# Conformer-style block: feed-forwards, windowed sink attention, gated convolution, split-precision matmuls

A Trainium2 kernel in raw Bass, and a series of changes to it. Each change is traced through the code, then its result is given.

Weights stream through a ring of four slots: SP loads `raw`, ACT copies it to `w_hi`, DVE writes the remainder to `w_lo`, and PE sums three products per block with `mm3`. `next_slot(n, ...)` prepares slot n + 4, so after it `s_hi` or `s_lo` stands at n + RING + 1; `load` waits on `s_lo`, and PE products wait on `s_lo` and `s_evac`. In `qkv` (slots 68 to 79) the PE permutes each biased chunk into `bank[6]` or `bank[7]`, and the DVE's `rotate` reads it there. `attention` runs 16 steps of scores, maxima, exponentials, normalisation, transposes into `bank[6]` and `bank[7]`, and value products; the output projection from slot WO = 80 starts within the last two of these steps. All order between engines comes from counting semaphores.

## The inputs

The reference program's inputs, by name, type and shape:

~~~text
x: float32 [1, 512, 1024]
norm_pre: float32 [2, 3, 1024]
norm_post: float32 [2, 3, 1024]
w_ffn_in: float32 [2, 2, 1024, 5632]
w_ffn_out: float32 [2, 2, 2816, 1024]
attn_w_qkv: float32 [1, 1024, 1536]
attn_b_qkv: float32 [1, 1536]
attn_w_o: float32 [1, 1024, 1024]
attn_b_o: float32 [1, 1024]
attn_sinks: float32 [1, 16]
conv_w_pw1: float32 [1, 1024, 2048]
conv_b_pw1: float32 [1, 2048]
conv_w_dw: float32 [1, 31, 1024]
conv_b_dw: float32 [1, 1024]
conv_ln_g: float32 [1, 1024]
conv_ln_b: float32 [1, 1024]
conv_w_pw2: float32 [1, 1024, 1024]
conv_b_pw2: float32 [1, 1024]
~~~

## The kernel

This version passes the check below. Parts that the changes do not touch are left out, as marked.

~~~python
from contextlib import ExitStack
import numpy as np
import concourse.bass as bass
from concourse import mybir
F32 = mybir.dt.float32
F32R = mybir.dt.float32r
BF16 = mybir.dt.bfloat16
ALU = mybir.AluOpType
ACT = mybir.ActivationFunctionType
AX = mybir.AxisListType
P = 128
D = 1024
T = 512
KD = D // P
FF = 2816
KF = FF // P
FFN_GROUPS = (8, 8, 6)
HEADS, KV, HD = 16, 4, 64
GROUP = HEADS // KV
ROT, THETA = HD // 4, 500000.0
NB = T // P
CW = 31
RING = 4
BLK = 8
SLOT = BLK * P
EPS, LN_EPS = 1e-6, 1e-5
PH = 4
NT = T // PH
GC = P // PH
GROUPS = P // GC
SHIFTS = (CW - 2 + PH) // PH + 1
PAD = SHIFTS - 1
TAPS = SHIFTS * PH
EARLY = 4
SUBS = 6
HALF_WEIGHT = (0, 2, 3, 5)
FFN_SLOTS = 2 * KF + KD * len(FFN_GROUPS)
QKV_SLOTS, DOWN_SLOTS, PW1_SLOTS = 12, KD, 2 * KD
FFN0 = 0
QKV = FFN0 + FFN_SLOTS
WO = QKV + QKV_SLOTS
FFN1 = WO + DOWN_SLOTS
FFN2 = FFN1 + FFN_SLOTS
PW1 = FFN2 + FFN_SLOTS
PW2 = PW1 + PW1_SLOTS
FFN3 = PW2 + DOWN_SLOTS
SLOTS = FFN3 + FFN_SLOTS
# ... lines 48 to 53 left out
N_COLS = _at
def head_of(cp, b, cc):
    c = 2 * cp + cc
    return (2 * (c // GROUP) + b) * GROUP + c % GROUP
def build_program(nc, stream, xT, cols_in, rope_c, rope_s, perm_in, ident_in, ident_b_in, mask_in, taps_in, conv_in,
                  u_dram, z_dram, outT):
    ctx = ExitStack()
    with ctx:
        def sb(name, shape, dt=F32):
            return ctx.enter_context(nc.sbuf_tensor(name, shape, dt))
        def sem(name):
            return ctx.enter_context(nc.semaphore(name))
# ... lines 66 to 71 left out
        G, U = sb("gate_tmp", [P, 2, T]), sb("up_tmp", [P, 2, T])
# ... lines 73 to 83 left out
        V = sb("V", [P, NB + 1, KV * HD])
# ... lines 85 to 111 left out
        bank = [ctx.enter_context(nc.psum_tensor(f"bank{i}", [P, T], F32)) for i in range(8)]
        STAT, BCAST = bank[4], bank[5]
# ... lines 114 to 130 left out
        s_dve = sem("vector_chain")
        s_qb, s_perm, s_rope = sem("qk_biased"), sem("qk_permuted"), sem("qk_rotated")
        s_v = sem("v_ready")
        s_qk, s_m, s_exp, s_p = sem("scores_ready"), sem("max_ready"), sem("exp_done"), sem("probs_ready")
        s_t, s_ta, s_tb = sem("probs_transposed"), sem("probT_prev"), sem("probT_own")
        s_pv, s_ohi, s_o = sem("pv_done"), sem("o_hi_ready"), sem("o_ready")
# ... lines 137 to 149 left out
        def col(name, i):
            return cols[:, COLS[name] + i:COLS[name] + i + 1]
        def blk(ring, s, k, width=P):
            return ring[:, s, k * width:(k + 1) * width]
# ... lines 154 to 156 left out
            def first_slots(half, done):
                at = slice(half * SLOT // 2, (half + 1) * SLOT // 2)
                for s in range(RING):
                    sp.dma_start(raw[:, s, at], stream[s, :, at]).then_inc(done[s], 16)
            def x_chunks(k0, k1):
                for k in range(k0, k1):
                    sp.dma_start(h[:, k, :], xT[k * P:(k + 1) * P, :]).then_inc(s_h0[k], 16)
# ... lines 164 to 169 left out
            def load(n, s):
                sp.wait_ge(s_lo, n + (1 - RING))
                sp.dma_start(raw[:, s, :], stream[bass.ds(n, 1), :, :].rearrange("a p n -> p (a n)")
                             ).then_inc(s_raw[s], 16)
            def loads(turn0, turn1):
                with sp.Fori(turn0, turn1) as i:
                    for s in range(RING):
                        load(RING * i + s, s)
            def by_groups(dram, j):
                return dram[j, :, :].rearrange("(g c) (q n) -> (c q) g n", g=GROUPS, q=PH)
            def load_taps(j):
                if j >= 2:
                    sp.wait_ge(s_mat, GROUPS * (j - 1))
                sp.dma_start(taps[:, j % 2, :, :, :].rearrange("p g m q -> p (g m q)"), taps_in[j, :, :]
                             ).then_inc(s_taps[j % 2], 16)
            def store_u(j):
                sp.wait_ge(s_u, j + 1)
                sp.dma_start(u_dram[j, :, :], u[j % 2]).then_inc(s_ud[j % 2], 16)
            def load_groups(j):
                sp.wait_ge(s_ud[j % 2], 16 * (j // 2 + 1))
                if j >= 2:
                    sp.wait_ge(s_cv, GROUPS * (j - 1))
                sp.dma_start(ug[:, j % 2, :, PAD:], by_groups(u_dram, j)).then_inc(s_ug[j % 2], 16)
            def store_z(j):
                sp.wait_ge(s_zc, j + 1)
                sp.dma_start(by_groups(z_dram, j), zg[j % 4]).then_inc(s_zd[j % 4], 16)
            def load_y(j):
                sp.wait_ge(s_zd[j % 4], 16 * (j // 4 + 1))
                sp.dma_start(y[:, j, :], z_dram[j, :, :]).then_inc(s_y[j], 16)
# ... lines 199 to 243 left out
        CONSTS = 7 * 16
        @block.tensor
        def _(pe):
            def mm3(out, lw, lx, first, last):
                nc.tensor.matmul(out, lw[0], lx[0], start=first, stop=False)
                nc.tensor.matmul(out, lw[0], lx[1], start=False, stop=False)
                return nc.tensor.matmul(out, lw[1], lx[0], start=False, stop=last)
            def x_block(s, k, last=KD - 1):
                return mm3(bank[s][:, :], (blk(w_hi, s, k), blk(w_lo, s, k)), (x_hi[:, k, :], x_lo[:, k, :]),
                           k == 0, k == last)
            def keep_warm(count):
                for _ in range(count):
                    nc.tensor.matmul(bank[7][:, :], ident_b[:, :], mask[:, 0, :], start=True, stop=True)
            def add_columns(src, first, last):
                for t in range(NB):
                    ins = nc.tensor.matmul(STAT[:, t:t + 1], src[:, t * P:(t + 1) * P], ones[:, 0:1],
                                           start=(first and t == 0), stop=last, skip_group_check=True)
                return ins
            def broadcast():
                return nc.tensor.matmul(BCAST[:, :], ones[:, :], sq[:, 0, :],
                                        start=True, stop=True)
# ... lines 265 to 296 left out
                def spread():
                    pe.wait_ge(s_diag, 2 * sub + 1)
                    if sub:
                        pe.wait_ge(s_h, KD * sub)
                    broadcast().then_inc(s_bc, 1)
                four_slots(n0, KD, lambda k: (s_xhi, KD * sub + k + 1), lambda k: (s_x, KD * sub + k + 1),
                           columns, spread)
            def body(n, s):
                pe.wait_ge(s_lo, n + 1)
                pe.wait_ge(s_evac, n + (1 - RING))
                for k in range(KD):
                    last = x_block(s, k)
                last.then_inc(s_mm, 1)
            def bodies(n0, count):
                with pe.Fori(0, count // RING) as i:
                    for s in range(RING):
                        body(RING * i + (n0 + s), s)
# ... lines 314 to 325 left out
            def post_stat(sub):
# ... lines 327 to 330 left out
                add_columns(ss, True, False)
                keep_warm(5)
                pe.wait_ge(s_fsq, KD * (sub + 1))
                add_columns(sq[:, 1, :], False, True).then_inc(s_stat, 1)
                keep_warm(5)
                pe.wait_ge(s_diag, 2 * sub + 2)
                pe.wait_ge(s_rpre, sub + 1)
                broadcast().then_inc(s_bc, 1)
                if sub < SUBS - 1:
                    keep_warm(10)
            def ffn(n0, index, sub):
                n, q = n0, KF * index
# ... lines 343 to 352 left out
                post_stat(sub)
            def qkv(n0, sub):
                first_body(n0, sub)
                pe.wait_ge(s_const, CONSTS)
                def permute(c):
                    pe.wait_ge(s_qb, c + 1)
                    if c >= 2:
                        pe.wait_ge(s_rope, c - 1)
                    src = kT[:, c, P:P + T] if c < 2 else qT[:, c - 2, :]
                    nc.tensor.matmul(bank[6 + c % 2][:, :], perm[:, :], src, start=True, stop=True
                                     ).then_inc(s_perm, 1)
                after = {4: (0, 1), 5: (2, 3), 6: (4, 5), 7: (6,), 8: (7,), 9: (8,)}
                for c in range(RING, 10):
                    body(n0 + c, c % RING)
                    for j in after[c]:
                        permute(j)
                for half in range(2):
                    n, s = n0 + 10 + half, 2 + half
                    pe.wait_ge(s_lo, n + 1)
                    for t in (2, 3, 0, 1):
                        if half == 0:
                            pe.wait_ge(s_evac, n0 + {2: 7, 3: 8, 0: 9, 1: 10}[t])
                        for kk in range(4):
                            k = 4 * half + kk
                            w = blk(w_hi, s, kk, 2 * P), blk(w_lo, s, kk, 2 * P)
                            tok = slice(t * P, (t + 1) * P)
                            last = mm3(bank[t][:, 0:2 * P], (x_hi[:, k, tok], x_lo[:, k, tok]), w,
                                       k == 0, k == KD - 1)
                    last.then_inc(s_mm, 1)
                    if half == 0:
                        permute(9)
                        scores(0)
            def scores(t):
                n, cp = divmod(t, 4)
                if t < 4:
                    pe.wait_ge(s_rope, 2 + 2 * (cp + 1))
                if t == 0:
                    pe.wait_ge(s_zeros, 2)
                    pe.wait_ge(s_rpre, 2)
                if t == 1:
                    pe.wait_ge(s_evac, QKV + QKV_SLOTS)
                if t >= 2:
                    pe.wait_ge(s_exp, t - 1)
                for b in range(2):
                    out = bank[(4, 0)[t % 2] + b]
                    nc.tensor.matmul(out[:, :], ident_b[:, :], mask[:, min(n, 1), :], start=True, stop=False)
                    for cc in range(2):
                        c, half = 2 * cp + cc, slice(b * HD, (b + 1) * HD)
                        last = nc.tensor.matmul(out[:, cc * 2 * P:(cc + 1) * 2 * P],
                                                qT[half, c, n * P:(n + 1) * P],
                                                kT[half, c // GROUP, n * P:(n + 2) * P],
                                                start=False, stop=(cc == 1))
                last.then_inc(s_qk, 1)
            def attention():
                def transposes(t):
                    if t:
                        pe.wait_ge(s_ta, t)
                        pe.wait_ge(s_tb, t)
                    if t in (1, steps - 2):
                        keep_warm(5)
                    pe.wait_ge(s_p, t + 1)
                    for kb in range(2):
                        for j in range(4):
                            last = nc.tensor.transpose(bank[6 + kb][:, j * P:(j + 1) * P],
                                                       prob[t % 2][:, j, kb * P:(kb + 1) * P], ident[:, :])
                    last.then_inc(s_t, 1)
                def values(t):
                    n, cp = divmod(t, 4)
                    kc = cp // 2
                    pe.wait_ge(s_ta, t + 1)
                    pe.wait_ge(s_tb, t + 1)
                    if t == 0:
                        pe.wait_ge(s_v, 2)
                    if t >= 2:
                        pe.wait_ge(s_o, t - 1)
                    for b in range(2):
                        for kb in range(2):
                            kv = 2 * kc + b
                            last = nc.tensor.matmul(bank[2 + t % 2][b * HD:(b + 1) * HD, 0:2 * P],
                                                    V[:, n + kb, kv * HD:(kv + 1) * HD],
                                                    probT[t % 2][:, kb, b * 2 * P:(b + 1) * 2 * P],
                                                    start=(kb == 0), stop=(kb == 1))
                    last.then_inc(s_pv, 1)
                def out_product(k0, k1):
                    for k in range(k0, k1):
                        if k == 0:
                            pe.wait_ge(s_exp, steps)
                        if k % 2 == 0:
                            pe.wait_ge(s_o, steps - 4 + k // 2 + 1)
                        for s in range(2):
                            if k == 0:
                                pe.wait_ge(s_lo, WO + s + 1)
                            last = mm3(bank[s][:, :], (blk(w_hi, s, k), blk(w_lo, s, k)),
                                       (a_hi[:, k, :], a_lo[:, k, :]), k == 0, k == KD - 1)
                            if k == KD - 1:
                                last.then_inc(s_mm, 1)
                def whole_product(n, s):
                    pe.wait_ge(s_lo, n + 1)
                    pe.wait_ge(s_evac, n + (1 - RING))
                    for k in range(KD):
                        last = mm3(bank[s][:, :], (blk(w_hi, s, k), blk(w_lo, s, k)),
                                   (a_hi[:, k, :], a_lo[:, k, :]), k == 0, k == KD - 1)
                    last.then_inc(s_mm, 1)
                steps = 4 * NB
                pe.wait_ge(s_rope, 10)
                keep_warm(6)
                transposes(0)
                scores(1)
                scores(2)
                for t in range(1, steps):
                    if t + 2 < steps:
                        scores(t + 2)
                    values(t - 1)
                    transposes(t)
                    if t == steps - 2:
                        out_product(0, 2)
                    if t == steps - 1:
                        out_product(2, 4)
                values(steps - 1)
                out_product(4, KD)
                for s in (2, 3):
                    whole_product(WO + s, s)
                with pe.Fori(1, KD // RING) as i:
                    for s in range(RING):
                        whole_product(RING * i + (WO + s), s)
            def convolution(n0, sub):
                def convolve(j):
                    pe.wait_ge(s_ug[j % 2], 16 * (j // 2 + 1))
                    if j == 0:
                        pe.wait_ge(s_zeros, 4)
                    if j >= 2:
                        pe.wait_ge(s_zg, j - 1)
                    for g in range(GROUPS):
                        pe.wait_ge(s_mat, GROUPS * j + g + 1)
                        for m in range(SHIFTS):
                            last = nc.tensor.matmul(bank[6 + j % 2][:, g * NT:(g + 1) * NT],
                                                    mats[g][:, m, :, :].rearrange("p c q -> p (c q)"),
                                                    ug[:, j % 2, g, m:m + NT], start=(m == 0), stop=(m == PAD))
                        last.then_inc(s_cv, 1)
                def sum_groups(out, src, first, last):
                    for g in range(GROUPS):
                        ins = nc.tensor.matmul(out[:, 0:NT], same_q, src[:, g, :], start=(first and g == 0),
                                               stop=(last and g == GROUPS - 1))
                    return ins
                def sum_early():
                    pe.wait_ge(s_rpre, sub + 1)
                    for j in range(EARLY):
                        pe.wait_ge(s_zg, j + 1)
                        last = sum_groups(BCAST, zg[j], j == 0, j == EARLY - 1)
                    last.then_inc(s_m0mm, 1)
                def sum_rest(j):
                    pe.wait_ge(s_zc, j + 1)
                    sum_groups(BCAST, zg[j % 4], j == EARLY, j == KD - 1).then_inc(s_dlmm, 1)
                def sum_squares(j):
                    if j == 0:
                        pe.wait_ge(s_root, 2 * sub + 1)
                    pe.wait_ge(s_zsq, j + 1)
                    sum_groups(STAT, zsq[j % 3], j == 0, j == KD - 1).then_inc(s_sqmm, 1)
                first_body(n0, sub)
                for j in range(2, KD - 2):
                    body(n0 + 2 * j, 2 * j % RING)
# ... lines 514 to 534 left out
            def layer_norm():
                keep_warm(3)
                pe.wait_ge(s_dldiag, 1)
                nc.tensor.matmul(bank[6][:, :], ones[:, :], dl_diag, start=True, stop=True).then_inc(s_lbc, 1)
# ... lines 539 to 562 left out
        def _(act):
            def next_slot(n, s, turn):
                act.wait_ge(s_raw[s], 16 * turn + 32)
                act.wait_ge(s_mm, n + 1)
                nc.scalar.activation(w_hi[:, s, :], raw[:, s, :], ACT.Copy).then_inc(s_hi, 1)
            def x_chunk(sub, k):
                nc.scalar.activation(x_hi[:, k, :], h[:, k, :], ACT.Copy, scale=col("pre", sub * KD + k)
                                     ).then_inc(s_xhi, 1)
                nc.scalar.activation(f[:, k, :], h[:, k, :], ACT.Square).then_inc(s_hsq, 1)
# ... lines 572 to 577 left out
            def keep_r_pre(sub):
                act.wait_ge(s_bc, 2 * sub + 1)
                nc.scalar.activation(r_pre[:, :], BCAST[:, :], ACT.Copy).then_inc(s_rpre, 1)
            def sqrt_table():
                nc.scalar.activation(tiny[:, 0:1], eps[:, 0:1], ACT.Sqrt)
            def pair_steps(n, s, turn, q, chunk, first=False):
                if not first:
                    next_slot(n, s, turn)
                act.wait_ge(s_evac, n + 1)
                g = G[:, (s // 2) % 2, :]
                nc.scalar.activation(g, g, ACT.Silu).then_inc(s_act, 1)
                act.wait_ge(s_prod, q + 1)
                nc.scalar.activation(a_hi[:, chunk, :], U[:, (s // 2) % 2, :], ACT.Copy).then_inc(s_ahi, 1)
                next_slot(n + 1, s + 1, turn)
            def down(n0, last_of=None):
                if last_of is None:
                    with act.Fori(0, KD // RING) as i:
                        for s in range(RING):
                            next_slot(RING * i + (n0 + s), s, i + n0 // RING)
                    return
                sqrt_table()
                for m in range(KD):
                    n, s = n0 + m, m % RING
                    if n + RING < SLOTS and m < KD - 1:
                        next_slot(n, s, n // RING)
                    act.wait_ge(s_evac, n + 1)
                    if m >= 3:
                        act.wait_ge(s_facc, (KD - 2) * last_of + m - 2)
                    nc.scalar.activation(ss[:, :] if m == 0 else sq[:, m % 2, :], f[:, m, :], ACT.Square
                                         ).then_inc(s_fsq, 1)
            def boundary(sub, n0):
                root_of(2 * sub + 2)
                if sub == SUBS - 1:
                    return
                next_slot(n0 - 1, RING - 1, n0 // RING - 1)
                for k in range(KD):
                    act.wait_ge(s_h, KD * sub + k + 1)
                    x_chunk(sub + 1, k)
                root_of(2 * sub + 3)
                next_slot(n0, 0, n0 // RING)
                keep_r_pre(sub + 1)
            def ffn(n0, index, sub):
                n, q = n0, KF * index
                for g, chunks in enumerate(FFN_GROUPS):
                    if g == 0:
                        for p in range(2):
                            pair_steps(n + 2 * p, 2 * p, n // RING, q + p, p, first=(p == 0))
                    with act.Fori(1 if g == 0 else 0, 2 * chunks // RING) as i:
                        for p in range(2):
                            pair_steps(RING * i + (n + 2 * p), 2 * p, i + n // RING, 2 * i + (q + p),
                                       bass.ds(2 * i + p, 1))
                    n += 2 * chunks
                    down(n, sub if g == len(FFN_GROUPS) - 1 else None)
                    n += KD
                    q += chunks
                boundary(sub, n0 + FFN_SLOTS)
            def qkv(n0):
                for c in range(QKV_SLOTS):
                    n, s = n0 + c, c % RING
                    if 1 <= c < RING:
                        next_slot(n, s, n // RING)
                    if 1 <= c <= 10:
                        act.wait_ge(s_evac, n)
                        dst = kT[:, c - 1, P:P + T] if c <= 2 else qT[:, c - 3, :]
                        nc.scalar.activation(dst, G[:, (c - 1) % 2, :], ACT.Identity, bias=col("b_qk", c - 1)
                                             ).then_inc(s_qb, 1)
                    if c == QKV_SLOTS - 1:
                        exps(0)
                    if c >= RING:
                        next_slot(n, s, n // RING)
            def exps(t):
                act.wait_ge(s_m, t + 1)
                if t >= 2:
                    act.wait_ge(s_t, t - 1)
                for b in range(2):
                    for cc in range(2):
                        j = 2 * b + cc
                        nc.scalar.activation(prob[t % 2][:, j, :],
                                             bank[(4, 0)[t % 2] + b][:, cc * 2 * P:(cc + 1) * 2 * P], ACT.Exp,
                                             bias=neg_m[:, t % 2, j:j + 1], scale=HD ** -0.5,
                                             accum_out=row_sum[:, t % 2, j:j + 1])
                nc.scalar.activation(sink_e[:, t % 2, :], sink_in[:, t % 2, :], ACT.Exp).then_inc(s_exp, 1)
            def attention():
                def copy_prev(t):
                    act.wait_ge(s_t, t + 1)
                    if t >= 2:
                        act.wait_ge(s_pv, t - 1)
                    nc.scalar.activation(probT[t % 2][:, 0, :], bank[6][:, :], ACT.Copy).then_inc(s_ta, 1)
                def out_hi(t):
                    n, cp = divmod(t, 4)
                    act.wait_ge(s_pv, t + 1)
                    nc.scalar.activation(a_hi[:, 2 * cp:2 * cp + 2, n * P:(n + 1) * P],
                                         bank[2 + t % 2][:, 0:2 * P].rearrange("p (c q) -> p c q", c=2), ACT.Copy
                                         ).then_inc(s_ohi, 1)
                steps = 4 * NB
                for t in range(steps):
                    if t + 1 < steps:
                        exps(t + 1)
                    if t:
                        out_hi(t - 1)
                    copy_prev(t)
                out_hi(steps - 1)
            def conv(n0):
                def square(j):
                    act.wait_ge(s_zc, j + 1)
                    if j >= 3:
                        act.wait_ge(s_sqmm, j - 2)
                    nc.scalar.activation(zsq[j % 3], zg[j % 4], ACT.Square).then_inc(s_zsq, 1)
                for j in range(KD):
                    for e in range(2):
                        n = n0 + 2 * j + e
                        if n > n0:
                            next_slot(n, n % RING, n // RING)
                        if (j, e) == (KD - 1, 0):
                            act.wait_ge(s_u, KD - 1)
                            for i in range(3):
                                square(i)
                    act.wait_ge(s_evac, n + 1)
                    g = G[:, j % 2, :]
                    nc.scalar.activation(g, g, ACT.Sigmoid, bias=col("b_pw1", KD + j)).then_inc(s_sig, 1)
                sqrt_table()
                for j in range(3, KD):
                    square(j)
                act.wait_ge(s_var, 1)
                nc.scalar.activation(std[:, :], var[:, :], ACT.Sqrt, bias=eps[:, 1:2]).then_inc(s_lroot, 1)
                nc.scalar.activation(tiny[:, 1:2], eps[:, 0:1], ACT.Silu)
                for m in range(KD):
                    act.wait_ge(s_z, m + 1)
                    nc.scalar.activation(f[:, m, :].rearrange("p (n q) -> p q n", q=PH),
                                         y[:, m, :].rearrange("p (q n) -> p q n", q=PH), ACT.Silu,
                                         bias=col("ln_b", m), scale=col("ln_g", m)).then_inc(s_zact, 1)
                    act.wait_ge(s_zact, m + 1)
                    nc.scalar.activation(a_hi[:, m, :], f[:, m, :], ACT.Copy).then_inc(s_zhi, 1)
# ... lines 711 to 722 left out
            root_of(1)
            next_slot(0, 0, 0)
            keep_r_pre(0)
            ffn(FFN0, 0, 0)
            qkv(QKV)
            attention()
            down(WO, 1)
            boundary(1, FFN1)
            ffn(FFN1, 1, 2)
# ... lines 732 to 737 left out
        def _(dve):
            chain = [0]
            def link(ins):
                chain[0] += 1
                ins.then_inc(s_dve, 1)
                dve.wait_ge(s_dve, chain[0])
            def next_slot(n, s):
                dve.wait_ge(s_hi, n + RING + 1)
                nc.vector.tensor_tensor(w_lo[:, s, :], raw[:, s, :], w_hi[:, s, :].bitcast(F32), ALU.subtract
                                        ).then_inc(s_lo, 1)
            def on_diagonals(done):
                link(nc.vector.reciprocal(r_col[:, :], root_col[:, :]))
                nc.vector.tensor_tensor(diag, ident[:, None, :].broadcast_to([P, NB, P]),
                                        r_col[:, :, None].broadcast_to([P, NB, P]), ALU.mult).then_inc(done, 1)
            def invert(count):
                dve.wait_ge(s_root, count)
                if count > 1:
                    dve.wait_ge(s_bc, count - 1)
                on_diagonals(s_diag)
            def x_lo_of(sub, k):
                dve.wait_ge(s_xhi, KD * sub + k + 1)
                nc.vector.scalar_tensor_tensor(out=x_lo[:, k, :], in0=h[:, k, :], scalar=col("pre", sub * KD + k),
                                               in1=x_hi[:, k, :].bitcast(F32), op0=ALU.mult, op1=ALU.subtract
                                               ).then_inc(s_x, 1)
            def add_h_square(sub, k):
                dve.wait_ge(s_hsq, KD * sub + k + 1)
                if k > 1:
                    dve.wait_ge(s_hacc, (KD - 2) * sub + k - 1)
                nc.vector.tensor_tensor(f[:, 0, :], f[:, 0, :], f[:, k, :], ALU.add).then_inc(s_hacc, 1)
            def scale_to(dst, s, n, rpre=None):
                dve.wait_ge(s_mm, n + 1)
                if rpre:
                    dve.wait_ge(s_rpre, rpre)
                nc.vector.tensor_tensor(dst, bank[s][:, :], r_pre[:, :], ALU.mult).then_inc(s_evac, 1)
            def pair_steps(n, s, q, chunk, rpre, first=False):
                p = (s // 2) % 2
                if not first:
                    next_slot(n, s)
                scale_to(G[:, p, :], s, n, rpre)
                scale_to(U[:, p, :], s + 1, n + 1)
# ... lines 778 to 781 left out
                nc.vector.tensor_tensor(a_lo[:, chunk, :], U[:, p, :], a_hi[:, chunk, :].bitcast(F32), ALU.subtract
                                        ).then_inc(s_a, 1)
                next_slot(n + 1, s + 1)
            def evacuate(n, s, m, how):
                dve.wait_ge(s_mm, n + 1)
# ... lines 787 to 793 left out
            def add_f_square(sub, m):
                dve.wait_ge(s_fsq, KD * sub + m + 1)
                if m > 1:
                    dve.wait_ge(s_facc, (KD - 2) * sub + m - 1)
                nc.vector.tensor_tensor(ss[:, :], ss[:, :], sq[:, m % 2, :], ALU.add).then_inc(s_facc, 1)
            def down(n0, how, last_of=None):
                if last_of is None:
                    with dve.Fori(0, KD // RING) as i:
                        for s in range(RING):
                            n = RING * i + (n0 + s)
                            next_slot(n, s)
                            evacuate(n, s, bass.ds(RING * i + s, 1), how)
                    return
                for m in range(KD):
# ... lines 808 to 811 left out
                    if n + RING < SLOTS and m < KD - 1:
                        next_slot(n, s)
            def boundary(sub, n0):
                invert(2 * sub + 2)
                if sub < SUBS - 1:
                    next_slot(n0 - 1, RING - 1)
                dve.wait_ge(s_bc, 2 * sub + 2)
                def normalise(k):
                    nc.vector.tensor_tensor(f[:, k, :], f[:, k, :], BCAST[:, :], ALU.mult).then_inc(s_dve, 1)
                    chain[0] += 1
                def add_residual(k):
                    dve.wait_ge(s_dve, chain[0])
                    nc.vector.scalar_tensor_tensor(out=h[:, k, :], in0=f[:, k, :], scalar=col("post", sub * KD + k),
                                                   in1=h[:, k, :], op0=ALU.mult, op1=ALU.add).then_inc(s_h, 1)
# ... lines 826 to 833 left out
                if not last:
                    x_lo_of(sub + 1, KD - 1)
                    invert(2 * sub + 3)
                    next_slot(n0, 0)
            def ffn(n0, index, sub):
                n, q = n0, KF * index
# ... lines 840 to 852 left out
            def qkv(n0):
                dve.wait_ge(s_const, CONSTS)
                def rotate(c):
                    x = kT[:, c, P:P + T] if c < 2 else qT[:, c - 2, :]
                    dve.wait_ge(s_perm, c + 1)
                    nc.vector.tensor_tensor(U[:, 0, :], bank[6 + c % 2][:, :], rs[:, :], ALU.mult)
                    link(nc.vector.tensor_tensor(U[:, 1, :], x, rc[:, :], ALU.mult))
                    nc.vector.tensor_tensor(x, U[:, 0, :], U[:, 1, :], ALU.add).then_inc(s_rope, 1)
                    dve.wait_ge(s_rope, c + 1)
                after = {4: (0, 1), 5: (2, 3), 6: (4, 5), 7: (6,), 8: (7,), 9: (8,), 10: (9,)}
                for c in range(QKV_SLOTS):
                    n, s = n0 + c, c % RING
                    if c == QKV_SLOTS - 1:
                        maxima(0)
                        normalise(0)
                    elif c:
                        next_slot(n, s)
                    if c < 10:
                        if c >= 2:
                            dve.wait_ge(s_qb, c - 1)
                        scale_to(G[:, c % 2, :], s, n, 2)
                    for j in after.get(c, ()):
                        rotate(j)
                dve.wait_ge(s_mm, n0 + QKV_SLOTS)
                for t in range(NB):
                    nc.vector.scalar_tensor_tensor(out=V[:, t + 1, :], in0=bank[t][:, 0:2 * P],
                                                   scalar=r_col[:, t:t + 1],
                                                   in1=cols[:, COLS["b_v"]:COLS["b_v"] + 2 * P],
                                                   op0=ALU.mult, op1=ALU.add).then_inc(s_evac if t < 2 else s_v, 1)
            def maxima(t):
                n, cp = divmod(t, 4)
                i = t % 2
                sinks = cols[:, COLS["sinks"] + 4 * cp:COLS["sinks"] + 4 * cp + 4]
                dve.wait_ge(s_qk, t + 1)
                if t >= 2:
                    dve.wait_ge(s_exp, t - 1)
                for b in range(2):
                    ins = nc.vector.reduce_max(mx[:, i, 2 * b:2 * b + 2],
                                               bank[(4, 0)[i] + b][:, :].rearrange("p (c k) -> p c k", c=2),
                                               axis=AX.X)
                link(ins)
                link(nc.vector.scalar_tensor_tensor(out=m_row[:, :], in0=mx[:, i, :], scalar=HD ** -0.5,
                                                    in1=sinks, op0=ALU.mult, op1=ALU.max))
                nc.vector.tensor_scalar(neg_m[:, i, :], m_row[:, :], -1.0, None, ALU.mult)
                nc.vector.tensor_tensor(sink_in[:, i, :], sinks, m_row[:, :], ALU.subtract).then_inc(s_m, 1)
            def normalise(t):
                i = t % 2
                dve.wait_ge(s_exp, t + 1)
                link(nc.vector.tensor_tensor(den[:, :], row_sum[:, i, :], sink_e[:, i, :], ALU.add))
                link(nc.vector.reciprocal(den[:, :], den[:, :]))
                for j in range(4):
                    ins = nc.vector.tensor_scalar(prob[i][:, j, :], prob[i][:, j, :], den[:, j:j + 1], None,
                                                  ALU.mult)
                ins.then_inc(s_p, 1)
            def attention():
                def copy_own(t):
                    dve.wait_ge(s_t, t + 1)
                    if t >= 2:
                        dve.wait_ge(s_pv, t - 1)
                    nc.vector.tensor_copy(probT[t % 2][:, 1, :], bank[7][:, :]).then_inc(s_tb, 1)
                def out_lo(t):
                    n, cp = divmod(t, 4)
                    at = slice(2 * cp, 2 * cp + 2), slice(n * P, (n + 1) * P)
                    dve.wait_ge(s_ohi, t + 1)
                    nc.vector.tensor_tensor(a_lo[:, at[0], at[1]],
                                            bank[2 + t % 2][:, 0:2 * P].rearrange("p (c q) -> p c q", c=2),
                                            a_hi[:, at[0], at[1]].bitcast(F32), ALU.subtract).then_inc(s_o, 1)
                steps = 4 * NB
                maxima(1)
                for t in range(steps):
                    if t:
                        normalise(t)
                    if t + 2 < steps:
                        maxima(t + 2)
                    if t:
                        out_lo(t - 1)
                    copy_own(t)
                    if t == 0:
                        next_slot(WO - 1, (WO - 1) % RING)
                out_lo(steps - 1)
            def conv(n0):
                def gate(j):
                    if j >= 2:
                        dve.wait_ge(s_ud[j % 2], 16 * (j // 2))
                    dve.wait_ge(s_sig, j + 1)
                    nc.vector.scalar_tensor_tensor(out=u[j % 2].rearrange("p (q n) -> p n q", q=PH),
                                                   in0=U[:, j % 2, :].rearrange("p (n q) -> p n q", q=PH),
                                                   scalar=col("b_pw1", j),
                                                   in1=G[:, j % 2, :].rearrange("p (n q) -> p n q", q=PH),
                                                   op0=ALU.add, op1=ALU.mult).then_inc(s_u, 1)
                def matrices(j):
                    shape = [P, SHIFTS, GC, PH]
                    dve.wait_ge(s_taps[j % 2], 16 * (j // 2 + 1))
                    for g in range(GROUPS):
                        if j:
                            dve.wait_ge(s_cv, GROUPS * (j - 1) + g + 1)
                        nc.vector.tensor_tensor(mats[g], same_c[:, None, :, None].broadcast_to(shape),
                                                taps[:, j % 2, g, :, None, :].broadcast_to(shape), ALU.mult
                                                ).then_inc(s_mat, 1)
                def biased(j):
                    dve.wait_ge(s_cv, GROUPS * (j + 1))
                    if j >= 4:
                        dve.wait_ge(s_zd[j % 4], 16)
                        dve.wait_ge(s_zsq, j - 3)
                    if j - 4 >= EARLY:
                        dve.wait_ge(s_dlmm, j - 4 - EARLY + 1)
                    nc.vector.tensor_tensor(zg[j % 4], bank[6 + j % 2][:, :].rearrange("p (g n) -> p g n", g=GROUPS),
                                            b_dw[:, GROUPS * j:GROUPS * (j + 1), None].broadcast_to([P, GROUPS, NT]),
                                            ALU.add).then_inc(s_zg, 1)
                def centre(j):
                    dve.wait_ge(s_zg, j + 1)
                    nc.vector.tensor_tensor(zg[j % 4], zg[j % 4], m0[:, None, :].broadcast_to([P, GROUPS, NT]),
                                            ALU.subtract).then_inc(s_zc, 1)
                def on_phases(out, v, done):
                    nc.vector.tensor_tensor(out.rearrange("p (q n) -> p q n", q=PH),
                                            ident[:, 0:PH, None].broadcast_to([P, PH, NT]),
                                            v[:, None, :].broadcast_to([P, PH, NT]), ALU.mult).then_inc(done, 1)
                for j in range(KD):
                    for e in range(2):
                        n = n0 + 2 * j + e
                        if n > n0:
                            next_slot(n, n % RING)
                        scale_to((U, G)[e][:, j % 2, :], n % RING, n, 5)
                        if (j, e) == (KD - 1, 0):
                            matrices(6)
                            biased(5)
                            centre(5)
                    gate(j)
                    if 1 <= j < KD - 2:
                        matrices(j - 1)
                    if 2 <= j < KD - 2:
                        biased(j - 2)
                    if j == KD - 2:
                        dve.wait_ge(s_m0mm, 1)
# ... lines 987 to 1018 left out
            def z_lo_of(m):
                dve.wait_ge(s_zhi, m + 1)
                nc.vector.tensor_tensor(a_lo[:, m, :], f[:, m, :], a_hi[:, m, :].bitcast(F32), ALU.subtract
                                        ).then_inc(s_zlo, 1)
# ... lines 1023 to 1042 left out
            invert(1)
            next_slot(0, 0)
            ffn(FFN0, 0, 0)
            qkv(QKV)
            attention()
            down(WO, "b_o", 1)
            boundary(1, FFN1)
            ffn(FFN1, 1, 2)
# ... lines 1051 to 1055 left out
def up_slots(w):
    n = w.shape[1] // P
    return w.reshape(KD, P, n, P).transpose(2, 1, 0, 3).reshape(n, P, SLOT)
def down_slots(w):
    k = w.shape[0] // P
    out = np.zeros((KD, P, BLK, P), w.dtype)
    out[:, :, :k] = w.reshape(k, P, KD, P).transpose(2, 1, 0, 3)
    return out.reshape(KD, P, SLOT)
# ... lines 1064 to 1100 left out
def group_tables():
    i = np.arange(P)
    same_c = (i[:, None] // PH == np.arange(GC)[None, :]).astype(np.float32)
    same_q = (i[:, None] % PH == i[None, :] % PH).astype(np.float32)
    return same_c, same_q
def kernel(x, norm_pre, norm_post, w_ffn_in, w_ffn_out, attn_w_qkv, attn_b_qkv, attn_w_o, attn_b_o, attn_sinks,
# ... lines 1107 to 1124 left out
    def cols(v):
        return v.reshape(-1, P).T
# ... lines 1127 to 1139 left out
    args = [nc.dram_tensor(n, a.shape, mybir.dt.from_np(a.dtype), kind="ExternalInput").ap() for n, a in ins.items()]
    out = nc.dram_tensor("outT", (D, T), F32, kind="ExternalOutput").ap()
    scratch = [nc.dram_tensor(n, (KD, P, T), F32).ap() for n in ("u_scratch", "z_scratch")]
# ... lines 1143 to 1146 left out
~~~

## The check

Each version is built for the chip and then run in the instruction-level simulator with its race detector on. The run must end, and the outputs must be finite and agree with the reference within bounds. A version can fail by a data race (a PSUM bank conflict among them), a semaphore race, a deadlock, NaN or inf, wrong values, a read of memory that it has not written, or a refusal by the build. The simulator fills memory that was never written with NaN and refuses most reads of bytes that still belong to an earlier tile.

## Change 1, to the kernel above

~~~diff
--- before.py
+++ after.py
@@ -454,8 +454,6 @@
                                    (a_hi[:, k, :], a_lo[:, k, :]), k == 0, k == KD - 1)
                     last.then_inc(s_mm, 1)
                 steps = 4 * NB
-                pe.wait_ge(s_rope, 10)
-                keep_warm(6)
                 transposes(0)
                 scores(1)
                 scores(2)
~~~

The change removes `pe.wait_ge(s_rope, 10)` and `keep_warm(6)` from the start of the PE's `attention`, so `transposes(0)` comes first. Two things are to be checked: whether the remaining `s_p` wait in `transposes(0)` places its writes to `bank[6]` and `bank[7]` after `rotate(8)` and `rotate(9)` have read them, and whether each early `scores` call waits for the rotated `qT` and `kT` it reads.

`transposes(0)` skips the `if t:` waits and runs `pe.wait_ge(s_p, t + 1)`, so it needs `s_p` >= 1. That count comes from `normalise(0)`, which the DVE issues at c == 11 of `qkv`. The DVE ran `rotate(8)` on `bank[6]` at c == 9 and `rotate(9)` on `bank[7]` at c == 10. Each ends with `dve.wait_ge(s_rope, c + 1)`, behind a linked instruction that follows the bank read, and the Trainium skill's page "PSUM — Partial Sum Buffer" calls the VectorE queue strict FIFO. So `s_rope` is 10 and both banks have been read before `s_p` can become 1.

`rotate(0)` and `rotate(1)` treat `kT`; `rotate(c)` from 2 treats `qT[:, c - 2, :]`. `scores(1)` reads `qT` chunks 2 and 3 and waits for `s_rope` >= 6. `scores(2)` reads chunks 4 and 5 and waits for 8. `scores(3)` reads chunks 6 and 7 and waits for 10, and all later scores follow it on the PE. Each count covers the chunks read and both `kT` chunks. `keep_warm(6)` left only products in `bank[7]` that `transposes(0)` overwrote.

Verdict: it passes the check.

Result: the version passed the check.

## Change 2, to the kernel above

~~~diff
--- before.py
+++ after.py
@@ -405,12 +405,12 @@
                 last.then_inc(s_qk, 1)
             def attention():
                 def transposes(t):
+                    pe.wait_ge(s_p, t + 1)
+                    if t == 0:
+                        pe.wait_ge(s_rope, 10)
                     if t:
                         pe.wait_ge(s_ta, t)
                         pe.wait_ge(s_tb, t)
-                    if t in (1, steps - 2):
-                        keep_warm(5)
-                    pe.wait_ge(s_p, t + 1)
                     for kb in range(2):
                         for j in range(4):
                             last = nc.tensor.transpose(bank[6 + kb][:, j * P:(j + 1) * P],
@@ -919,6 +919,7 @@
                                             a_hi[:, at[0], at[1]].bitcast(F32), ALU.subtract).then_inc(s_o, 1)
                 steps = 4 * NB
                 maxima(1)
+                next_slot(WO - 1, (WO - 1) % RING)
                 for t in range(steps):
                     if t:
                         normalise(t)
@@ -927,8 +928,6 @@
                     if t:
                         out_lo(t - 1)
                     copy_own(t)
-                    if t == 0:
-                        next_slot(WO - 1, (WO - 1) % RING)
                 out_lo(steps - 1)
             def conv(n0):
                 def gate(j):
~~~

The change reorders the waits in `transposes`, adds an `s_rope` wait at t == 0, drops its `keep_warm(5)`, and moves the DVE's `next_slot(WO - 1, ...)` to just after `maxima(1)`. Two things are to be checked: whether the `s_hi` count that the moved `next_slot` awaits can arrive without later DVE work, and whether `transposes(t)` writes `bank[6]` and `bank[7]` only after their earlier readers finish.

The moved call is `next_slot(79, 3)`, which waits for `s_hi` >= 79 + RING + 1 = 84. The ACT supplies 84 with its own `next_slot` for n = 79 at c == 11 of `qkv`, behind `exps(0)`. `exps(0)` needs `s_m` >= 1, given by `maxima(0)`. The copy needs `s_mm` >= 80, which the DVE has itself awaited in `dve.wait_ge(s_mm, n0 + QKV_SLOTS)`, and `s_raw[3]` >= 336, whose `load(83, 3)` needs `s_lo` >= 80 while `s_lo` is already 83. None of this lies behind the moved call. It raises `s_lo` to 84 once, and `s_mm` >= 80 means slot 79 is no longer being read.

At t == 0 the earlier readers of `bank[6]` and `bank[7]` are `rotate(8)` and `rotate(9)`. `s_rope` >= 10 is awaited before `keep_warm(6)` and again in `transposes(0)`. For t >= 1 the readers are `copy_prev(t - 1)`, raising `s_ta` to t, and `copy_own(t - 1)`, raising `s_tb` to t. `transposes(t)` waits for both counts and for `s_p` >= t + 1, and the order of these waits changes nothing.

Verdict: it passes the check.

Result: the version passed the check.

## Change 3, on top of change 2

~~~diff
--- before.py
+++ after.py
@@ -454,7 +454,6 @@
                                    (a_hi[:, k, :], a_lo[:, k, :]), k == 0, k == KD - 1)
                     last.then_inc(s_mm, 1)
                 steps = 4 * NB
-                pe.wait_ge(s_rope, 10)
                 keep_warm(6)
                 transposes(0)
                 scores(1)
~~~

The change removes `pe.wait_ge(s_rope, 10)` from the start of the PE's `attention`, leaving `keep_warm(6)` and the waits inside `transposes(0)`. Two things are to be checked: whether the waits in `transposes(0)` order its writes to `bank[6]` after `rotate(8)` has read it, and whether `keep_warm(6)` writes `bank[7]` only after `rotate(9)` has read it.

`transposes(0)` waits for `s_p` >= 1 and `s_rope` >= 10 before its first write. `rotate(8)`, the last reader of `bank[6]`, raises `s_rope` to 9, and `normalise(0)` comes after it on the DVE. The writes to `bank[6]` are therefore ordered behind that read.

`keep_warm(6)` now opens `attention` and issues six matmuls into `bank[7]` with no wait of its own. In `qkv` the PE had waited for `s_rope` >= 8 in `permute(9)`, `s_rope` >= 4 in `scores(0)`, `s_evac` >= 78 in half 0 and `s_lo` >= 80 in half 1. The furthest of these along the DVE's program is `s_evac` 78, raised by `scale_to` at c == 9. Behind it the DVE still has `rotate(8)`, `next_slot(78, 2)` and `rotate(9)`, whose first instruction reads `bank[6 + c % 2]`, which is `bank[7]`.

No semaphore puts that read before the warm-up writes; the `s_rope` wait in `transposes(0)` stands after them. The Trainium skill's page "PSUM — Partial Sum Buffer" says that two engines meeting in one bank and quadrant are not arbitrated, and the warm-up product can also replace the permuted chunk.

Verdict: it fails with a data race.

Result: the version failed with a data race.

~~~text
PsumBankConflict: PSUM bank conflict (core 0): PE WRITE(bank7) and the earlier DVE READ(bank7) both use PSUM bank 7, partitions 0-31, and nothing orders them: the earlier instruction is DVE instruction #300 and engine PE is only synchronized with DVE instructions through #295. Two engines may not access one 2048-byte PSUM bank within the same 32-partition quadrant at the same time, reads included and whether or not their bytes overlap (here partitions 0-127 on DVE and 0-127 on PE): the bank is one single-ported RAM per partition and the hardware does not arbitrate. On trn2 the NEFF runs to completion and NRT reports TRAINIUM_NC_ERROR_TYPE_PSUM_COLLISION (NRT_EXEC_COMPLETED_WITH_ERR, code 1004), a colliding read can return corrupted data and a colliding Activation or DVE write is mostly dropped; measured for every pairing of a PE write, an Activation read or write and a DVE read or write in one block, clean across quadrants and across banks. Order the two with a semaphore wait, or put them on different banks. (neuron-cc's scheduler fences such pairs, in a pass concourse does not run; Tile serializes the accesses to each PSUM bank.)
[cut]
~~~

## Change 4, on top of change 2

~~~diff
--- before.py
+++ after.py
@@ -454,8 +454,6 @@
                                    (a_hi[:, k, :], a_lo[:, k, :]), k == 0, k == KD - 1)
                     last.then_inc(s_mm, 1)
                 steps = 4 * NB
-                pe.wait_ge(s_rope, 10)
-                keep_warm(6)
                 transposes(0)
                 scores(1)
                 scores(2)
@@ -643,7 +641,7 @@
                                              ).then_inc(s_qb, 1)
                     if c == QKV_SLOTS - 1:
                         exps(0)
-                    if c >= RING:
+                    if c:
                         next_slot(n, s, n // RING)
             def exps(t):
                 act.wait_ge(s_m, t + 1)
@@ -928,6 +926,8 @@
                     if t:
                         out_lo(t - 1)
                     copy_own(t)
+                    if t == 0:
+                        next_slot(WO - 1, (WO - 1) % RING)
                 out_lo(steps - 1)
             def conv(n0):
                 def gate(j):
~~~

The change removes the `s_rope` wait and `keep_warm(6)` before `transposes(0)`, widens the ACT's later `next_slot` condition in `qkv` to `if c:`, and adds a DVE `next_slot(WO - 1, ...)` at t == 0. Two things are to be checked: whether the ACT raises `s_hi` once per slot for c from 1 to 3, and whether the DVE raises `s_lo` once for slot `WO + 3`.

`boundary` runs `next_slot(n0, 0, n0 // RING)` with n0 = 68 as its last `next_slot`, which leaves `s_hi` at 73. At c == 1 the ACT runs `next_slot(69, 1, 17)` under `if 1 <= c < RING:`, then the bias step, then the same call under `if c:`. Both copies write `w_hi[:, 1, :]`, and both wait for `s_raw[1]` >= 304 and `s_mm` >= 70. The bias step between them waits only for `s_evac` >= 69, from the DVE's `scale_to` at c == 0. Nothing ahead of the second copy waits on the first copy's `s_hi`. The Trainium skill's page "ScalarE: Activation LUTs" states that back-to-back ACTIVATEs overlap, so queue order does not show that the first write has ended. The two writes of `w_hi[:, 1, :]` race.

While `raw` is unchanged both copies carry the same values, so that overlap alone breaks only the simulator's rule. The count is a fault on a chip too: after c == 3 `s_hi` is 79 where 76 is due.

On the DVE, `next_slot(79, 3)` runs after `maxima(1)` and again at t == 0, taking `s_lo` to 84 and then 85. That second fault lies in `attention`, long after c == 1.

Verdict: it fails with a data race.

Result: the version failed with a data race.

~~~text
RaceCondition: Single-core race (core 0)
WRITE(w_hi) without proper synchronization with prior op WRITE(w_hi) which is Activation instruction #169, but this WRITE is only synchronized with Activation instructions through #168.
Prior Instruction I-6662 : ACT Activation wait:S[slot_multiplied]>=70 out=[dt.float32r@w_hi_set+1024:[[4096, 128], [1, 1024]]] in=[dt.float32@w_raw_set+1024:[[4096, 128], [1, 1024]], 0, 1, 0] func=ActivationFunctionType.Copy  update:S[weight_hi]++1
Current Instruction I-6667 : ACT Activation wait:S[slot_multiplied]>=70 out=[dt.float32r@w_hi_set+1024:[[4096, 128], [1, 1024]]] in=[dt.float32@w_raw_set+1024:[[4096, 128], [1, 1024]], 0, 1, 0] func=ActivationFunctionType.Copy  update:S[weight_hi]++1
~~~

## Change 5, on top of change 2

~~~diff
--- before.py
+++ after.py
@@ -454,8 +454,6 @@
                                    (a_hi[:, k, :], a_lo[:, k, :]), k == 0, k == KD - 1)
                     last.then_inc(s_mm, 1)
                 steps = 4 * NB
-                pe.wait_ge(s_rope, 10)
-                keep_warm(6)
                 transposes(0)
                 scores(1)
                 scores(2)
@@ -634,8 +632,6 @@
             def qkv(n0):
                 for c in range(QKV_SLOTS):
                     n, s = n0 + c, c % RING
-                    if 1 <= c < RING:
-                        next_slot(n, s, n // RING)
                     if 1 <= c <= 10:
                         act.wait_ge(s_evac, n)
                         dst = kT[:, c - 1, P:P + T] if c <= 2 else qT[:, c - 3, :]
@@ -643,7 +639,7 @@
                                              ).then_inc(s_qb, 1)
                     if c == QKV_SLOTS - 1:
                         exps(0)
-                    if c >= RING:
+                    if c:
                         next_slot(n, s, n // RING)
             def exps(t):
                 act.wait_ge(s_m, t + 1)
~~~

The change removes the `s_rope` wait and `keep_warm(6)` before `transposes(0)`, and makes the ACT's `qkv` call `next_slot` after the bias step for every c from 1. Two things are to be checked: whether the waits inside `transposes(0)` protect `bank[6]` and `bank[7]` until `rotate` has read them, and whether the ACT's `s_evac` waits and the DVE's `s_hi` waits form no cycle.

`transposes(0)` waits for `s_p` >= 1 and then `s_rope` >= 10. `s_rope` reaches 10 with the final sum of `rotate(9)`, which follows the reads of `bank[6]` in `rotate(8)` and of `bank[7]` in `rotate(9)`. With `keep_warm(6)` gone, the first PE writes to either bank after `permute(9)` are these transposes, so both reads are over. `scores(1)` and `scores(2)` keep their own `s_rope` waits of 6 and 8.

From c == 4 the ACT already ran its bias before `next_slot`, so only c = 1, 2, 3 change. There the bias waits for `s_evac` 69, 70, 71, raised by `scale_to` at DVE steps 0, 1, 2. Step 0 has no `next_slot`. Steps 1 and 2 first wait for `s_hi` 74 and 75, which the ACT raises at its own c == 1 and c == 2, before the bias that needs them. Those `scale_to` calls need `s_mm` 69 to 71, below the 70 to 72 that the same ACT steps demand in `next_slot`. The chain always falls to a smaller c and ends. Each slot still gets one copy, so `s_hi` reaches 84 for the DVE's `next_slot(79, 3)`.

Verdict: it passes the check.

Result: the version passed the check.

## Change 6, to the kernel above

~~~diff
--- before.py
+++ after.py
@@ -643,7 +643,7 @@
                                              ).then_inc(s_qb, 1)
                     if c == QKV_SLOTS - 1:
                         exps(0)
-                    if c >= RING:
+                    if c:
                         next_slot(n, s, n // RING)
             def exps(t):
                 act.wait_ge(s_m, t + 1)
~~~

The change widens the condition on the ACT's second `next_slot` call in `qkv` from `if c >= RING:` to `if c:`, keeping the first call for c from 1 to 3. Two things are to be checked: whether each `next_slot` copy into `w_hi[:, s, :]` finishes before `load` refills `raw[:, s, :]`, and whether `s_hi` rises once per slot, as the DVE's `next_slot` wait assumes.

`load(77, 1)` refills `raw[:, 1, :]` once `s_lo` >= 77 + (1 - RING) = 74. The DVE's `next_slot(69, 1)` raises that after `s_hi` >= 74, and `s_hi` stood at 73 after the `boundary` call for n = 68. The first ACT copy at c == 1 supplies 74 and is therefore finished before the refill. The second copy of the same slot, made under `if c:`, is covered by no such count.

For c from 1 to 3 both conditions hold, so `next_slot` runs twice per slot: `s_hi` goes to 74 and 75 at c == 1 and to 79 after c == 3, where 76 is due. At c == 1 both copies write `w_hi[:, 1, :]` behind identical waits, `s_raw[1]` >= 304 and `s_mm` >= 70. The bias between them waits for `s_evac` >= 69, from the DVE. Nothing ahead of the second copy waits for the first to end, so the second write of `w_hi[:, 1, :]` races with it.

The race stands at the second copy itself, while the refill and the surplus act through later DVE and SP steps. Equal bytes would make that overlap harmless on a chip, but `next_slot(70, 2)` on the DVE then passes its `s_hi` >= 75 before slot 74 is copied.

Verdict: it fails with a data race.

Result: the version failed with a data race.

~~~text
RaceCondition: Single-core race (core 0)
WRITE(w_hi) without proper synchronization with prior op WRITE(w_hi) which is Activation instruction #169, but this WRITE is only synchronized with Activation instructions through #168.
Prior Instruction I-6678 : ACT Activation wait:S[slot_multiplied]>=70 out=[dt.float32r@w_hi_set+1024:[[4096, 128], [1, 1024]]] in=[dt.float32@w_raw_set+1024:[[4096, 128], [1, 1024]], 0, 1, 0] func=ActivationFunctionType.Copy  update:S[weight_hi]++1
Current Instruction I-6683 : ACT Activation wait:S[slot_multiplied]>=70 out=[dt.float32r@w_hi_set+1024:[[4096, 128], [1, 1024]]] in=[dt.float32@w_raw_set+1024:[[4096, 128], [1, 1024]], 0, 1, 0] func=ActivationFunctionType.Copy  update:S[weight_hi]++1
~~~
